# A change to a kernel

A Trainium2 kernel in Tile. Each change is traced through the code before it is run; then its result is given, and at the end why.

## The inputs

From the reference program:

~~~python
D_MODEL = 1024
BATCH = 1
SEQ = 256
DEPTH = 1
HEAD_DIM = 64
MIX_WIDTH = D_MODEL
ATT_HEADS = 8
GDN_HEADS = 8
ATT_WIDTH = ATT_HEADS * HEAD_DIM
GDN_WIDTH = GDN_HEADS * HEAD_DIM
MOBA_BLOCK = 256
MOBA_TOPK = 3
MOBA_QCHUNK = 32
GDN_CHUNK = 64
CONV_WIDTH = 4
D_FF = 4 * D_MODEL
REL_BUCKETS = 32
REL_MAX_EXACT = 16
REL_MAX_DIST = 128
EPS = 1e-6
IN_SIZES = [ATT_WIDTH, ATT_WIDTH, ATT_WIDTH, 3 * GDN_WIDTH, GDN_WIDTH, GDN_HEADS, GDN_HEADS]
IN_COLS = sum(IN_SIZES)
CONV_WIDTH_2 = D_MODEL
CONV_K = 3
RET_HEADS = 4
RET_QK_DIM = D_MODEL // RET_HEADS
RET_V_DIM = 2 * RET_QK_DIM
RET_QK = RET_HEADS * RET_QK_DIM
RET_V = RET_HEADS * RET_V_DIM
CHUNK = 128
ROPE_BASE = 10000.0
D_FF_2 = -(-8 * D_MODEL // (3 * 256)) * 256
IN_SIZES_2 = (CONV_WIDTH_2, CONV_WIDTH_2, CONV_WIDTH_2, RET_QK, RET_QK, RET_V, RET_V, D_MODEL, D_MODEL)
N_IN = sum(IN_SIZES_2)
_drawn_inputs = setup_inputs
def setup_inputs(seed=0):
    out = dict(first_inputs(seed))
    for name, value in second_inputs(seed + 1).items():
        if name != "x":
            out[name + "_2"] = value
    return out
def setup_inputs(seed=0):
    import zlib
    import numpy as np
    out = dict(_drawn_inputs(seed))
    spreads = {}
    factors = {'g_ret_2': 6.306, 'g_ffn_2': 3.732}
    for name, (base, spread) in spreads.items():
        noise = np.random.default_rng([zlib.crc32(name.encode()), seed]).standard_normal(out[name].shape)
        drawn = base * np.exp(spread * noise) if base else spread * noise
        out[name] = __import__('jax').numpy.asarray(drawn.astype(out[name].dtype))
    for name, factor in factors.items():
        out[name] = (out[name] * factor).astype(out[name].dtype)
    return out
~~~

## The kernel

This version passes the check below.

~~~python
import math
from contextlib import ExitStack, contextmanager
import numpy as np
import concourse.bass as bass
import concourse.tile as tile
from concourse import mybir
from concourse._compat import with_exitstack
from concourse.masks import make_identity
F32 = mybir.dt.float32
F32R = mybir.dt.float32r
AF = mybir.ActivationFunctionType
ALU = mybir.AluOpType
AX = mybir.AxisListType
PSUM = bass.MemoryType.PSUM
S = 256
D = 1024
NH = 8
EPS = 1e-6
NEG = -1e30
FF1 = 4096
FF2 = 2816
FUSED = (1,)
OFF = (4, 3)
WT0 = 6
TAIL_DOWN = ((0, 5), (1, 5))
TAIL_FF = 5
TAIL_A = ((0, 4), (1, 4))
TAIL_R = ((0, 3), (1, 3))
TAIL_O = ((0, 5), (1, 5))
YR_OFF = 1
WBUFS = 6
RBUFS = 3
GATE_H = ("sq", "xh", "xh", None, "ln")
GATE_L = ("xs", "xl", "xl", None, "g")
TAIL = 4
FILL = (1.3, 2.6, 3.9, 7.8, 1.3, 2.6, 1.3, 3.9, 3.9, 2.6, 2.6, 7.8, 2.6, 7.8)
BANKS = {"mm": 3, "sd": 3, "at": 2}
SLOTS = {"t": 20, "g": 26, "j": 2, "n": 4, "h": 5, "k": 8}
def shape_constants():
    p = np.arange(128)
    i, c = p % 64, p // 64
    j = np.arange(64)
    f32 = np.float32
    items = {}
    freqs = f32(10000.0) ** (-np.arange(0, 256, 2, dtype=f32) / f32(256))
    ang = np.arange(S, dtype=f32)[None, :] * freqs[:, None].astype(f32)
    items["cos"] = np.cos(ang)
    items["sin"] = np.sin(ang)
    items["tri"] = i[:, None] <= j[None, :]
    items["ones_bd"] = c[:, None] == c[None, :]
    items["ntri"] = -1.0 * ((c[:, None] == c[None, :]) & (p[:, None] <= p[None, :]))
    items["aft"] = (c[:, None] == c[None, :]) & (p[:, None] > p[None, :])
    for s in (16, 32):
        items[f"lev{s}"] = (
            (i[:, None] // (2 * s) == j[None, :] // (2 * s))
            & (i[:, None] % (2 * s) >= s)
            & (j[None, :] % (2 * s) < s)
        )
    items["eye16"] = np.tile((np.arange(16)[:, None] == np.arange(16)[None, :]).reshape(1, 256), (128, 1))
    n = np.arange(S)
    m = np.arange(2)[None, :, None] * 128 + p[:, None, None]
    items["dpos"] = np.maximum(n[None, None, :] - m, 0).reshape(128, -1)
    items["dneg"] = np.maximum(m - n[None, None, :], 0).reshape(128, -1)
    items["rmask"] = (i[:, None] // 16) == np.arange(4)[None, :]
    items["chunk"] = c[:, None] == np.arange(2)[None, :]
    d = np.arange(256)
    big = 16 + (np.log(np.maximum(d, 1).astype(f32) / f32(16)) / f32(math.log(8.0)) * f32(16)).astype(np.int32)
    bucket = np.where(d < 16, d, np.minimum(big, 31))
    hot = np.zeros((128, 256))
    hot[:32] = np.arange(32)[:, None] == bucket[None, :]
    items["hot"] = hot
    order = ("tri", "ones_bd", "ntri", "aft", "chunk", "rmask", "lev16", "lev32", "eye16", "hot",
             "cos", "sin", "dpos", "dneg")
    offs, cols, o = {}, [], 0
    for k in order:
        v = items[k]
        w = v.shape[1]
        if o % 512 + w > 512 or k == "cos":
            cols.append(np.zeros((128, -o % 512), f32))
            o += -o % 512
        offs[k] = (o, w)
        cols.append(v.astype(f32))
        o += w
    return np.ascontiguousarray(np.concatenate(cols, axis=1)), offs
CONST, COFF = shape_constants()
NMIX = COFF["cos"][0] // 512
@with_exitstack
def body(ctx: ExitStack, tc: tile.TileContext, I: dict, cst: bass.AP, out: bass.AP, dbg=None):
    nc = tc.nc
    P = 128
    def dump(name, ap):
        if dbg is not None:
            dbg(name, ap)
    const = ctx.enter_context(tc.tile_pool(name="const", bufs=1))
    wpool = ctx.enter_context(tc.tile_pool(name="wpool", bufs=1))
    xpool = ctx.enter_context(tc.tile_pool(name="xpool", bufs=1))
    small = ctx.enter_context(tc.tile_pool(name="small", bufs=3))
    psum = ctx.enter_context(tc.tile_pool(name="psum", bufs=1, space=PSUM))
    dram = ctx.enter_context(tc.tile_pool(name="dram", bufs=1, space=bass.MemoryType.DRAM))
    uid = [0]
    def nm(s):
        uid[0] += 1
        return f"{s}_{uid[0]}"
    def T2(name, dt=F32, shape=None, tag="t"):
        return xpool.tile(shape or [P, 512], dt, tag=tag, name=nm(name), bufs=SLOTS[tag])
    def G2(name, dt=F32, shape=None):
        return T2(name, dt, shape, "g")
    def T1(name, tag="h"):
        return xpool.tile([P, 256], F32, tag=tag, name=nm(name), bufs=SLOTS[tag])
    def sm(name, n):
        return small.tile([P, n], F32, tag=f"{name}{n}", name=nm(name))
    def bank(tag):
        return psum.tile([P, 512], F32, tag=tag, name=nm(tag), bufs=BANKS[tag])
    def mmps():
        return bank("mm")
    def sdps():
        return bank("sd")
    def atps():
        return bank("at")
    def act(o, i, f, **kw):
        nc.scalar.activation(o, i, f, **kw)
    def tt(o, a, b, op, eng=None):
        (eng or nc.vector).tensor_tensor(o, a, b, op=op)
    def stt(o, a, s, b, op0, op1):
        nc.vector.scalar_tensor_tensor(o, a, s, b, op0=op0, op1=op1)
    MUL, ADD, SUB, MAX = ALU.mult, ALU.add, ALU.subtract, ALU.max
    ones = const.tile([P, P], F32, name="ones")
    nc.vector.memset(ones, 1.0)
    act(ones[:, 0:1], ones[:, 0:1], AF.Square)
    x = xpool.tile([P, 2, D], F32, tag="x", name="x")
    xin = I["x"][0].rearrange("(t p) d -> p t d", p=P)
    def load_x(t):
        for gs in (slice(0, 512), slice(512, D)):
            nc.sync.dma_start(x[:, t, gs], xin[:, t, gs])
    load_x(0)
    last, started = {}, []
    @contextmanager
    def after(what):
        if what in last:
            with tc.issue_after(last[what].ins):
                yield
        else:
            yield
    def row_bcast(name, eng=None):
        a = I[name]
        h = [xpool.tile([P, 512], F32, tag="wb", name=nm("wb"), bufs=4) for _ in range(2)]
        with after("pow"):
            for i in range(2):
                (eng or nc.gpsimd).dma_start(h[i], bass.AP(tensor=a.tensor, offset=a.offset + i * 512,
                                                           ap=[[0, P], [1, 512]]))
        return h
    load_x(1)
    wb_pre = row_bcast("pre_mix_norm", nc.sync)
    ident = const.tile([P, P], F32, name="ident")
    make_identity(nc, ident)
    neghalf = const.tile([P, 32], F32, name="neghalf")
    nc.gpsimd.memset(neghalf, -0.5)
    zero = const.tile([P, 256], F32, name="zero")
    nc.gpsimd.memset(zero, 0.0)
    CT = {}
    def load_consts(first, n):
        for i in range(first, first + n):
            CT[i] = T2("cs") if i else C0
            with after("pow"):
                nc.gpsimd.dma_start(CT[i], cst[:, i * 512:(i + 1) * 512])
    def C(name):
        o, w = COFF[name]
        return CT[o // 512][:, o % 512:o % 512 + w]
    def load_w(w, k0, nk, c0, ncol):
        raw = wpool.tile([P, nk, ncol], F32, tag="raw", name=nm("raw"), bufs=RBUFS)
        nc.sync.dma_start(raw, w[k0 * P:(k0 + nk) * P, c0:c0 + ncol].rearrange("(k p) n -> p k n", p=P))
        H = wpool.tile([P, nk, ncol], F32R, tag="wh", name=nm("wh"), bufs=WBUFS)
        L = wpool.tile([P, nk, ncol], F32R, tag="wl", name=nm("wl"), bufs=WBUFS)
        n = len(started)
        started.append(1)
        with after(GATE_H[n] if n < len(GATE_H) else None):
            act(H, raw, AF.Copy)
        with after(GATE_L[n] if n < len(GATE_L) else None):
            tt(L, raw, H.bitcast(F32), SUB)
        return H, L
    def mm(o, a, b, start=True, stop=True):
        nc.tensor.matmul(o, a, b, start=start, stop=stop)
    def mm3(o, lh, ll, rh, rl, start, stop):
        mm(o, lh, rh, start, False)
        mm(o, lh, rl, False, False)
        mm(o, ll, rh, False, stop)
    class Chan:
        def __init__(self, n, name, tags="tt"):
            self.h, self.l = [], []
            self.grow(n, name, tags)
        def grow(self, n, name, tags):
            self.h += [T2(name + "h", F32R, [P, 2, S], tags[0]) for _ in range(n // 2)]
            self.l += [T2(name + "l", F32R, [P, 2, S], tags[1]) for _ in range(n // 2)]
        def at(self, k, t=None):
            s = slice(0, S) if t is None else slice(t * P, (t + 1) * P)
            return self.h[k // 2][:, k % 2, s], self.l[k // 2][:, k % 2, s]
    def gemm_tok_steps(w, c0, X, evac):
        ps = [mmps() for _ in range(2)]
        for q in range(4):
            H, L = load_w(w, 2 * q, 2, c0, 512)
            for t in range(2):
                for k in range(2):
                    kk = 2 * q + k
                    mm3(ps[t], *X.at(kk, t), H[:, k, :], L[:, k, :], kk == 0, kk == 7)
            if q == 3:
                for t in range(2):
                    evac(t, ps[t])
            yield 2.6
    later = []
    def put_off(f, n):
        later.append([n, f])
    def piece():
        for it in list(later):
            it[0] -= 1
            if it[0] <= 0:
                later.remove(it)
                it[1]()
    def gemm_ch_steps(w, c0, X, evac):
        ps = mmps()
        for f in range(2):
            H, L = load_w(w, 0, 8, c0 + f * P, P)
            o = ps[:, f * 256:(f + 1) * 256]
            for k in range(8):
                XH, XL = X.at(k)
                mm(o, H[:, k, :], XH, k == 0, False)
                mm(o, H[:, k, :], XL, False, False)
                last["step"] = nc.tensor.matmul(o, L[:, k, :], XH, start=False, stop=k == 7)
            if f == 1:
                evac(ps)
            piece()
            yield 2.6
    def gemm_tok(*a):
        for _ in gemm_tok_steps(*a):
            pass
    def gemm_ch(*a):
        for _ in gemm_ch_steps(*a):
            pass
    GS = [slice(0, 512), slice(512, D)]
    class GemmK:
        def __init__(self, w, nk, quarters=False):
            self.w, self.nk, self.k, self.ps, self.held = w, nk, 0, None, {}
            self.cols = GS + [slice(512, 768), slice(768, D)]
            self.parts = ((0, 1), (0, 2, 3) if quarters else (0, 1))
        def load(self, kk):
            if self.ps is None:
                self.ps = [[mmps(), mmps()], [mmps(), atps()]]
                if len(self.parts[1]) == 3:
                    self.ps[1].extend((self.ps[1][1], sdps()))
            if kk not in self.held:
                self.held[kk] = load_w(self.w, kk, 1, 0, D)
            return self.held[kk]
        def use(self, X, kk, t, g):
            H, L = self.load(kk)
            gs = self.cols[g]
            mm3(self.ps[t][g][:, :gs.stop - gs.start], *X.at(kk, t), H[:, 0, gs], L[:, 0, gs],
                kk == 0, kk == self.nk - 1)
        def rows(self, X, t, ks, by_half=False):
            for kk in ks:
                self.load(kk)
            for kk, g in ([(kk, g) for g in self.parts[t] for kk in ks] if by_half
                          else [(kk, g) for kk in ks for g in self.parts[t]]):
                self.use(X, kk, t, g)
        def step(self, X):
            for t in range(2):
                self.rows(X, t, (self.k,))
            self.k += 1
        def finish(self, X, tail=((0, TAIL), (1, TAIL))):
            while self.k < self.nk - sum(c for t, c in tail if t == 0):
                self.step(X)
            at = [self.k, self.k]
            for n, (t, c) in enumerate(tail):
                ks = range(at[t], at[t] + c)
                at[t] += c
                self.rows(X, t, ks, at[t] == self.nk)
            return self.ps
    def gemm_k(w, nk, X, *a):
        return GemmK(w, nk).finish(X, *a)
    def gemm_head(groups, X):
        ps = [[None] * 2 for _ in groups]
        def use(gr, q, t, H, L):
            if q == 0:
                ps[gr][t] = atps() if (gr, t) == (0, 1) else mmps()
            for k in range(2):
                kk = 2 * q + k
                mm3(ps[gr][t], *X.at(kk, t), H[:, k, :], L[:, k, :], kk == 0, kk == 7)
            if q == 3:
                groups[gr][2](t, ps[gr][t])
            piece()
        chunks = [(gr, q) for gr in range(2) for q in range(4)]
        for part in (chunks[:6], chunks[6:]):
            W = [load_w(groups[gr][0], 2 * q, 2, groups[gr][1], 512) for gr, q in part]
            for t in range(2):
                for (gr, q), hl in zip(part, W):
                    use(gr, q, t, *hl)
    def rstd(o, ss, n, dim):
        ms = sm("ms", n)
        nc.vector.tensor_scalar(ms, ss, 1.0 / dim, EPS, op0=MUL, op1=ADD)
        tt(o, ms, neghalf[:, :n], ALU.pow, nc.gpsimd)
    def split_T(ps, X, k0, t, scale=None):
        v = [ps[:, j * 256:(j + 1) * 256].rearrange("p (k n) -> p k n", k=2) for j in range(2)]
        tk = slice(t * P, (t + 1) * P)
        hv = [X.h[k0 // 2 + j][:, :, tk] for j in range(2)]
        lv = [X.l[k0 // 2 + j][:, :, tk] for j in range(2)]
        for j in range(2):
            kw = {} if scale is None else {"scale": scale}
            last["xh"] = nc.scalar.activation(hv[j], v[j], AF.Copy, **kw)
        for j in range(2):
            if scale is None:
                last["xl"] = nc.vector.tensor_tensor(lv[j], v[j], hv[j].bitcast(F32), op=SUB)
            else:
                stt(lv[j], v[j], scale, hv[j].bitcast(F32), MUL, SUB)
    def rms_of(srcs, gate="xs"):
        ss = sm("ss", 2)
        for i in range(2):
            last["sq"] = nc.scalar.activation(T2("junk", tag="j"), srcs[i], AF.Square, scale=1.0 / 32, accum_out=ss[:, i:i + 1])
        ms, r = sm("ms", 1), sm("r", 1)
        with after(gate):
            stt(ms, ss[:, 0:1], EPS, ss[:, 1:2], ADD, ADD)
        last["pow"] = nc.gpsimd.tensor_tensor(r, ms, neghalf[:, :1], op=ALU.pow)
        return r
    def rms_row(xt, wb, fused=False, gate="xs"):
        xs = [T2("xs", tag="n") for _ in range(2)]
        if not fused:
            for i in range(2):
                tt(xs[i], xt[:, GS[i]], wb[i], MUL)
        r = rms_of([xt[:, gs] for gs in GS], gate)
        for i in range(2):
            if fused:
                last["xs"] = nc.vector.scalar_tensor_tensor(xs[i], xt[:, GS[i]], r, wb[i], op0=MUL, op1=MUL)
            else:
                last["xs"] = nc.vector.tensor_scalar(xs[i], xs[i], r, None, op0=MUL)
        return xs
    def rms_T(xt, wb, X, t):
        row_T(rms_row(xt, wb, t in FUSED), X, t)
    def row_T(row, X, t):
        for i, xs in enumerate(row):
            ps = atps() if i else sdps()
            for k in range(4):
                nc.tensor.transpose(ps[:, k * P:(k + 1) * P], xs[:, k * P:(k + 1) * P], ident)
            split_T(ps, X, 4 * i, t)
    def post_norm_add(ps, wb, xt):
        r = rms_of(ps)
        tmp = [T2("pw", tag="n") for _ in range(2)]
        for i in range(2):
            tt(tmp[i], ps[i], wb[i], MUL)
        for i in range(2):
            stt(xt[:, GS[i]], tmp[i], r, xt[:, GS[i]], MUL, ADD)
    xr = [rms_row(x[:, t, :], wb_pre, True, None) for t in range(2)]
    C0 = T2("cs")
    X = Chan(8, "xT")
    for t in range(2):
        row_T(xr[t], X, t)
        last[f"xh{t}"], last[f"xl{t}"] = last["xh"], last["xl"]
    rows = const.tile([P, P], F32, name="rows")
    nc.gpsimd.memset(rows, 0.0)
    gnw_ = I["gdn_norm_w"]
    with after("pow"):
        nc.gpsimd.dma_start(rows[0:48, :], I["conv_w"][0].rearrange("j (f p) -> (j f) p", p=P))
        nc.gpsimd.dma_start(rows[48:72, :], I["w_conv_2"][0].rearrange("j (f p) -> (j f) p", p=P))
        nc.gpsimd.dma_start(rows[72:88, :], I["g_ret_2"][0].rearrange("(f p) -> f p", p=P))
        nc.gpsimd.dma_start(rows[88:89, :], bass.AP(tensor=gnw_.tensor, offset=gnw_.offset, ap=[[0, 2], [1, 64]]))
    chan = const.tile([P, P], F32, name="chan")
    tap1 = lambda j, f: chan[:, j * 12 + f:j * 12 + f + 1]
    tap2 = lambda j, f: chan[:, 48 + j * 8 + f:49 + j * 8 + f]
    gret = lambda f: chan[:, 72 + f:73 + f]
    gnw = chan[:, 88:89]
    def head_scalars(names):
        h = const.tile([P, 8 * 2 if names[0] == "A_log" else 8], F32, name=nm("hs"))
        w = h.shape[1] // 2
        with after("pow"):
            for i, n in enumerate(names):
                a = I[n]
                nc.gpsimd.dma_start(h[:, i * w:(i + 1) * w], bass.AP(tensor=a.tensor, offset=a.offset, ap=[[0, P], [1, w]]))
        return h
    hs = head_scalars(("A_log", "dt_bias"))
    load_consts(0, NMIX)
    def log1p_exp_neg_abs(src, n):
        a, u, w, l, d, rw = (sm("lp" + c, n) for c in "auwldr")
        act(a, src, AF.Abs)
        act(u, a, AF.Exp, scale=-1.0)
        nc.vector.tensor_scalar(w, u, 1.0, None, op0=ADD)
        last["ln"] = nc.scalar.activation(l, w, AF.Ln)
        stt(d, w, -1.0, u, ADD, SUB)
        nc.vector.reciprocal(rw, w)
        tt(d, d, rw, MUL)
        tt(l, l, d, SUB)
        return l
    w_in = I["w_in"][0]
    def h8(ap):
        return ap.rearrange("p (h d) -> p h d", h=8)
    def a4(ap):
        return ap.rearrange("p (a n) -> p a n", a=4)
    def hb(ap):
        return ap[:, :, None].to_broadcast([P, 8, 64])
    def cb(name):
        return C(name)[:, None, :].to_broadcast([P, 8, 64])
    def pe(ap, e):
        return ap.rearrange("p (a e d) -> p a e d", a=4, e=2)[:, :, e, :]
    Y, Z, V = [None] * 6, [None] * 2, [None] * 2
    QT, KT = [None] * 2, [None] * 2
    BIAS, LG, PT = {}, {}, {}
    mix = Chan(0, "mix")
    def qkv(i):
        def conv_evac(ps):
            acc = T2("acc", tag="j")
            y = T2("y", tag="n")
            xp = [ps[:, j * S:(j + 1) * S] for j in range(2)]
            a = [acc[:, j * S:(j + 1) * S] for j in range(2)]
            for j in range(2):
                act(a[j], xp[j], AF.Copy, scale=tap1(3, 2 * i + j))
            for tap, sh in ((2, 1), (1, 2), (0, 3)):
                for j in range(2):
                    stt(a[j][:, sh:], xp[j][:, :S - sh], tap1(tap, 2 * i + j), a[j][:, sh:], MUL, ADD)
            act(y, acc, AF.Silu)
            Y[i] = y.rearrange("p (j n) -> p j n", j=2)
            dump(f"y{i}", y)
        yield from gemm_ch_steps(w_in, 1536 + 256 * i, X, conv_evac)
    def att_in(i):
        def qk_evac(ps):
            s_ = T2("aqk")
            act(s_, ps, AF.Copy)
            (QT if i < 2 else KT)[i % 2] = s_.rearrange("p (a n) -> p a n", a=2)
        yield from gemm_ch_steps(w_in, 256 * i, X, qk_evac)
    def z_in():
        def z_evac(t, ps):
            Z[t] = T2("z")
            act(Z[t], ps, AF.Silu)
        yield from gemm_tok_steps(w_in, 3072, X, z_evac)
    def v_in():
        def v_evac(t, ps):
            V[t] = T2("av")
            act(V[t], ps, AF.Copy)
        yield from gemm_tok_steps(w_in, 1024, X, v_evac)
    vd = dram.tile([8, 512], F32, name="vd")
    def bias_in():
        relT = const.tile([32, 8], F32, name="relT")
        with after("pow"):
            nc.gpsimd.dma_start(relT, I["rel_bias"].rearrange("h b -> b h"))
        vps = sdps()
        mm(vps[:8, :256], relT, C("hot")[:32, :])
        vec = T2("vec", tag="j")
        nc.gpsimd.memset(vec, NEG)
        nc.vector.tensor_copy(vec[:8, 127:383], vps[:8, :256])
        nc.sync.dma_start(vd, vec[:8, :])
    def bias_tile(a, e):
        v = vd[:, :]
        b = T2("bias")
        nc.sync.dma_start(b, bass.AP(tensor=v.tensor, offset=v.offset + (4 * a + e) * 512,
                                       ap=[[1, P], [1024, 2], [1, 256]]))
        BIAS[a, e] = b.rearrange("p (a k) -> p a k", a=2)[:, :, ::-1]
    def logits(a, e):
        er = slice(e * 64, (e + 1) * 64)
        pl0, pl1 = atps(), atps()
        for j in range(2):
            q_, k_ = QT[a][er, j, :], KT[a][er, j, :]
            mm(pl0[:, j * P:(j + 1) * P], q_[:, 0:P], k_[:, 0:P])
            mm(pl1[:, j * S:(j + 1) * S], q_[:, P:S], k_)
        bs = BIAS[a, e]
        lg0, lg1 = T1("lg0", "k"), T2("lg1")
        l0 = lg0.rearrange("p (j k) -> p j k", j=2)
        l1 = lg1.rearrange("p (j k) -> p j k", j=2)
        stt(l0, pl0[:, 0:S].rearrange("p (j k) -> p j k", j=2), 0.125, bs[:, :, P:S], MUL, ADD)
        stt(l1, pl1.rearrange("p (j k) -> p j k", j=2), 0.125, bs, MUL, ADD)
        nm_, sm_, rs_ = sm("nmx", 4), sm("sme", 4), sm("rse", 4)
        nc.vector.tensor_reduce(nm_[:, 0:2], l0, axis=AX.X, op=MAX, negate=True)
        nc.vector.tensor_reduce(nm_[:, 2:4], l1, axis=AX.X, op=MAX, negate=True)
        for j in range(2):
            act(l0[:, j, :], l0[:, j, :], AF.Exp, bias=nm_[:, j:j + 1], accum_out=sm_[:, j:j + 1])
            act(l1[:, j, :], l1[:, j, :], AF.Exp, bias=nm_[:, 2 + j:3 + j], accum_out=sm_[:, 2 + j:3 + j])
        nc.vector.reciprocal(rs_, sm_)
        for j in range(2):
            nc.vector.tensor_scalar(l0[:, j, :], l0[:, j, :], rs_[:, j:j + 1], None, op0=MUL)
            nc.vector.tensor_scalar(l1[:, j, :], l1[:, j, :], rs_[:, 2 + j:3 + j], None, op0=MUL)
        LG[a, e] = l0, l1
        yield 1.3
    def probs_T(a, e):
        l0, l1 = LG[a, e]
        pt0, pt1 = T2("pt0"), T1("pt1", "k")
        pp, pp1 = atps(), atps()
        for j in range(2):
            nc.tensor.transpose(pp[:, j * S:j * S + P], l0[:, j, :], ident)
            nc.tensor.transpose(pp[:, j * S + P:(j + 1) * S], l1[:, j, 0:P], ident)
            nc.tensor.transpose(pp1[:, j * P:(j + 1) * P], l1[:, j, P:S], ident)
        act(pt0, pp, AF.Copy)
        act(pt1, pp1[:, 0:S], AF.Copy)
        PT[a, e] = pt0.rearrange("p (j n) -> p j n", j=2), pt1.rearrange("p (j n) -> p j n", j=2)
        yield 0.7
    def att_out(a):
        mix.grow(2, "mix", "tt")
        po = atps()
        for j in range(2):
            for e in range(2):
                er = slice(e * 64, (e + 1) * 64)
                h = 2 * (2 * a + j) + e
                hc = slice(h * 64, (h + 1) * 64)
                mm(po[er, j * S:(j + 1) * S], V[0][:, hc], PT[a, e][0][:, j, :], True, False)
                mm(po[er, j * S + P:(j + 1) * S], V[1][:, hc], PT[a, e][1][:, j, :], False, True)
        act(mix.h[a], po.rearrange("p (j n) -> p j n", j=2), AF.Copy)
        tt(mix.l[a], po.rearrange("p (j n) -> p j n", j=2), mix.h[a].bitcast(F32), SUB)
        dump(f"oatt{a}", mix.h[a].bitcast(F32).rearrange("p j n -> p (j n)"))
        yield 2.0
    def fill():
        yield from qkv(2)
        yield from qkv(3)
        yield "k"
        yield from qkv(0)
        bias_in()
        yield from qkv(1)
        yield "q"
        yield from qkv(4)
        yield from qkv(5)
        yield "v"
        bias_tile(0, 0)
        yield from att_in(0)
        yield from att_in(2)
        yield from logits(0, 0)
        bias_tile(0, 1)
        yield from att_in(1)
        yield from logits(0, 1)
        bias_tile(1, 0)
        yield from z_in()
        yield "z"
        yield from probs_T(0, 0)
        yield from att_in(3)
        yield from logits(1, 0)
        bias_tile(1, 1)
        yield from probs_T(0, 1)
        yield from v_in()
        yield from logits(1, 1)
        yield from att_out(0)
        yield from probs_T(1, 0)
        yield from w_out_steps(2)
        yield from probs_T(1, 1)
        yield from att_out(1)
    side, passed = fill(), set()
    def go(what):
        while what not in passed if isinstance(what, str) else what > 0:
            c = next(side, None)
            if c is None:
                return
            if isinstance(c, str):
                passed.add(c)
            elif not isinstance(what, str):
                what -= c
    wout = GemmK(I["w_out"][0], 8)
    def w_out_steps(upto):
        while wout.k < upto:
            wout.step(mix)
            yield 2.6
    H, L = load_w(w_in, 0, 8, 3584, 16)
    pab = sdps()
    for k in range(8):
        XH, XL = X.at(k)
        mm(pab[:16, :S], H[:, k, :], XH, k == 0, False)
        mm(pab[:16, :S], H[:, k, :], XL, False, False)
        last["pab"] = nc.tensor.matmul(pab[:16, :S], L[:, k, :], XH, start=False, stop=k == 7)
    go(FILL[0])
    abT = T1("abT")
    last["ab"] = nc.vector.tensor_copy(abT[:16, :S], pab[:16, :S])
    with after("pab"):
        pc = sdps()
        nc.tensor.transpose(pc[:, :P], rows, ident)
    nc.vector.tensor_copy(chan, pc[:, :P])
    pab2 = sdps()
    for t in range(2):
        nc.tensor.transpose(pab2[:, t * 16:(t + 1) * 16], abT[:16, t * P:(t + 1) * P], ident[:16, :16])
    ab = sm("ab", 32)
    nc.vector.tensor_copy(ab, pab2[:, :32])
    ab = ab.rearrange("p (t c) -> p t c", t=2)
    nA = sm("nA", 8)
    with after("xh"):
        act(nA, hs[:, 0:8], AF.Exp)
    xa = sm("xa", 16)
    tt(xa.rearrange("p (t h) -> p t h", t=2), ab[:, :, 0:8], hs[:, None, 8:16].to_broadcast([P, 2, 8]), ADD)
    beta = sm("beta", 16)
    act(beta.rearrange("p (t h) -> p t h", t=2), ab[:, :, 8:16], AF.Exp, scale=-1.0)
    nc.vector.tensor_scalar(beta, beta, 1.0, None, op0=ADD)
    nc.vector.reciprocal(beta, beta)
    sp = log1p_exp_neg_abs(xa, 16)
    stt(sp, xa, 0.0, sp, MAX, ADD)
    g = sm("g", 16)
    last["g"] = nc.vector.scalar_tensor_tensor(
        g.rearrange("p (t h) -> p t h", t=2), sp.rearrange("p (t h) -> p t h", t=2), -1.0,
        nA[:, None, :].to_broadcast([P, 2, 8]), op0=MUL, op1=MUL)
    dump("g", g)
    dump("beta", beta)
    go("k")
    def tile_h(ap, t):
        return ap[:, t * 8:(t + 1) * 8]
    R1 = [G2("R1") for _ in range(2)]
    for t in range(2):
        tt(h8(R1[t]), hb(tile_h(g, t)), cb("tri"), MUL)
    gm = sm("gm", 32)
    tt(gm.rearrange("p (t c h) -> p t c h", t=2, c=2),
       g.rearrange("p (t h) -> p t h", t=2)[:, :, None, :].to_broadcast([P, 2, 2, 8]),
       C("chunk")[:, None, :, None].to_broadcast([P, 2, 2, 8]), MUL)
    EU, EB, EA = [], [], []
    for t in range(2):
        px = sdps()
        mm(px, C("ones_bd"), R1[t], True, False)
        mm(h8(px), C("ntri"), hb(tile_h(g, t)), False, True)
        ea = G2("ea")
        act(ea, px, AF.Abs)
        EA.append(ea)
    pg = sdps()
    mm(pg[:, 0:16], C("ntri"), g)
    mm(pg[:, 16:32], C("aft"), g)
    mm(pg[:, 32:64], ones, gm)
    go(FILL[1])
    def tok_major(i0, t):
        ps = sdps()
        for f in range(4):
            nc.tensor.transpose(ps[:, f * P:(f + 1) * P], Y[i0 + f // 2][:, f % 2, t * P:(t + 1) * P], ident)
        return ps
    def inv_norm(p_, name):
        sq = G2("sq")
        act(sq, p_, AF.Square)
        ss = sm("ss" + name, 8)
        nc.vector.tensor_reduce(ss, h8(sq), axis=AX.X, op=ADD)
        r = sm("rn" + name, 8)
        rstd(r, ss, 8, 1.0)
        return r
    def turned(src):
        ps = sdps()
        for a in range(4):
            nc.tensor.transpose(ps[:, a * P:(a + 1) * P], src[:, a * P:(a + 1) * P], ident)
        return ps
    def pair_products(kt, rt, out, scale):
        ga = sdps(), sdps()
        for c in range(2):
            cr = slice(c * 64, (c + 1) * 64)
            for a in range(4):
                for e in range(2):
                    er = slice(e * 64, (e + 1) * 64)
                    mm(ga[e][cr, a * 64:(a + 1) * 64], a4(kt)[er, a, cr], a4(rt)[er, a, cr])
        for e in range(2):
            tt(pe(out, e), a4(ga[e][:, 0:256]), pe(scale, e), MUL)
    UN, BS = 64 * 65, 16 * 65
    md, td, ud = (dram.tile([128, BS], F32, name=n) for n in ("md", "td", "ud"))
    def in_units(d, t, c):
        d = d[:, :]
        return bass.AP(tensor=d.tensor, offset=d.offset + (16 * t + c) * UN, ap=[[64, 64], [2 * UN, 8], [1, 64]])
    def in_blocks(d):
        d = d[:, :]
        return bass.AP(tensor=d.tensor, offset=d.offset, ap=[[BS, P], [64, 16], [1, 16]])
    KBE, KD, KT_, MM, BL = [], [], [], [], []
    for d in (td, ud):
        nc.sync.dma_start(d[:, :].rearrange("p (r n) -> p r n", r=5),
                          zero[:, None, :208].to_broadcast([P, 5, 208]))
    pk = [tok_major(2, t) for t in range(2)]
    rk = [inv_norm(pk[t], "k") for t in range(2)]
    go(FILL[2])
    kn = [G2("kn") for t in range(2)]
    for t in range(2):
        tt(h8(kn[t]), h8(pk[t]), hb(rk[t]), MUL)
    for t in range(2):
        kt = G2("kt")
        tn = turned(kn[t])
        act(kt, tn, AF.Copy)
        KT_.append(kt)
    for t in range(2):
        ee = G2("ee")
        act(ee, EA[t], AF.Exp, scale=-1.0)
        eb = G2("eb")
        tt(h8(eb), h8(ee), hb(tile_h(beta, t)), MUL, nc.gpsimd)
        eu = G2("eu")
        tt(h8(eu), h8(ee), cb("tri"), MUL, nc.gpsimd)
        EU.append(eu)
        EB.append(eb)
        dump(f"eu{t}", eu)
    EC, ER, GL, FB = sm("ec", 16), sm("er", 16), sm("gl", 32), sm("fb", 16)
    act(EC, pg[:, 0:16], AF.Exp, scale=-1.0)
    act(ER, pg[:, 16:32], AF.Exp)
    act(GL, pg[:, 32:64], AF.Exp)
    tt(FB, beta, EC, MUL)
    go(FILL[3])
    for t in range(2):
        m = G2("m")
        pair_products(KT_[t], KT_[t], m, EB[t])
        MM.append(m)
        for c in range(2):
            nc.sync.dma_start(in_units(md, t, c), h8(m)[c * 64:(c + 1) * 64])
        dump(f"kn{t}", kn[t])
        dump(f"m{t}", m)
    def units(ps, lhs, rhs):
        for h in range(8):
            for c in range(2):
                cr, hc = slice(c * 64, (c + 1) * 64), slice(h * 64, (h + 1) * 64)
                mm(ps[cr, hc], lhs(cr, hc), rhs(cr, hc))
    for t in range(2):
        kbe, kd = G2("kbe"), G2("kd")
        tt(h8(kbe), h8(kn[t]), hb(tile_h(FB, t)), MUL, nc.gpsimd)
        tt(h8(kd), h8(kn[t]), hb(tile_h(ER, t)), MUL, nc.gpsimd)
        KBE.append(kbe)
        KD.append(kd)
    go("q")
    go(FILL[4])
    VB, AT, QDT = [], [], []
    pq = [tok_major(0, t) for t in range(2)]
    rq = [inv_norm(pq[t], "q") for t in range(2)]
    tb_, ub_, mb_, tmp_ = (T1(n) for n in ("tb", "ub", "mb", "tmpb"))
    tb, ub, mb, tmp = (z_.rearrange("p (i j) -> p i j", i=16) for z_ in (tb_, ub_, mb_, tmp_))
    nc.gpsimd.tensor_copy(tb_, C("eye16"))
    nc.sync.dma_start(mb, in_blocks(md))
    for j in range(15):
        n, w = 15 - j, j + 1
        tt(tmp[:, :n, :w], mb[:, j + 1:, j:j + 1].to_broadcast([P, n, w]),
           tb[:, j:j + 1, :w].to_broadcast([P, n, w]), MUL, nc.gpsimd)
        tt(tb[:, j + 1:, :w], tb[:, j + 1:, :w], tmp[:, :n, :w], SUB, nc.gpsimd)
    last["sub"] = nc.gpsimd.tensor_copy(ub, tb.rearrange("p i j -> p j i"))
    nc.sync.dma_start(in_blocks(td), tb)
    nc.sync.dma_start(in_blocks(ud), ub)
    for t in range(2):
        bl = []
        for s in (16, 32):
            b = G2("b")
            with after("sub"):
                tt(h8(b), h8(MM[t]), cb(f"lev{s}"), MUL, nc.gpsimd)
            bl.append(b)
        BL.append(bl)
    go(FILL[5])
    qn, qd = [G2("qn") for t in range(2)], [G2("qd") for t in range(2)]
    for t in range(2):
        fq, fqd = sm("fq", 8), sm("fqd", 8)
        nc.vector.tensor_scalar(fq, rq[t], 0.125, None, op0=MUL)
        tt(fqd, fq, tile_h(EC, t), MUL)
        tt(h8(qn[t]), h8(pq[t]), hb(fq), MUL)
        tt(h8(qd[t]), h8(pq[t]), hb(fqd), MUL)
        dump(f"qn{t}", qn[t])
    qt = []
    for t in range(2):
        qt.append(G2("qt"))
        tn = turned(qn[t])
        act(qt[t], tn, AF.Copy)
        QDT.append(G2("qdt"))
        tn = turned(qd[t])
        act(QDT[t], tn, AF.Copy)
    go(FILL[6])
    for t in range(2):
        at = G2("at")
        pair_products(KT_[t], qt[t], at, EU[t])
        AT.append(at)
        dump(f"at{t}", at)
    go("v")
    go(FILL[7])
    for t in range(2):
        vb = G2("vb")
        tv = tok_major(4, t)
        tt(h8(vb), h8(tv), hb(beta[:, t * 8:(t + 1) * 8]), MUL)
        VB.append(vb)
    go(FILL[8])
    U, T = [None] * 2, [None] * 2
    for t in range(2):
        T[t], U[t] = G2("T"), G2("U")
        for d, o in ((ud, U[t]), (td, T[t])):
            for c in range(2):
                nc.sync.dma_start(h8(o)[c * 64:(c + 1) * 64], in_units(d, t, c))
        dump(f"u16{t}", U[t])
    go(FILL[9])
    for si, s in enumerate((16, 32)):
        q, pt = [None] * 2, [None] * 2
        for t in range(2):
            ps = sdps()
            b, u0 = BL[t][si], U[t]
            units(ps, lambda cr, hc: b[cr, hc], lambda cr, hc: u0[cr, hc])
            q[t] = G2("Q")
            act(q[t], ps, AF.Copy)
        go(FILL[10])
        tn = [None] * 2
        for t in range(2):
            qq, t0 = q[t], T[t]
            if s < 32:
                pt = sdps()
                units(pt, lambda cr, hc: qq[cr, hc], lambda cr, hc: t0[cr, hc])
                tn[t] = G2("T")
                tt(tn[t], t0, pt, SUB)
        for t in range(2):
            qq, t0, u0 = q[t], T[t], U[t]
            pu = sdps()
            units(pu, lambda cr, hc: t0[cr, hc], lambda cr, hc: qq[cr, hc])
            U[t] = G2("U")
            tt(U[t], u0, pu, SUB)
        T = tn
        go(FILL[11])
    for t in range(2):
        dump(f"u{t}", U[t])
    USB, WT = [], []
    for t in range(2):
        pu = sdps()
        units(pu, lambda cr, hc: U[t][cr, hc], lambda cr, hc: VB[t][cr, hc])
        us = G2("us")
        act(us, pu, AF.Copy)
        wt = G2("wt")
        for c in range(2):
            cr = slice(c * 64, (c + 1) * 64)
            pw = sdps()
            for h in range(8):
                hc = slice(h * 64, (h + 1) * 64)
                e, a = h % 2, h // 2
                mm(pw[e * 64:(e + 1) * 64, a * 64:(a + 1) * 64], KBE[t][cr, hc], U[t][cr, hc])
            act(wt[:, c * 256:(c + 1) * 256], pw[:, :256], AF.Copy)
        USB.append(us)
        WT.append(wt.rearrange("p (c a n) -> p c a n", c=2, a=4))
        dump(f"us{t}", us)
        dump(f"wt{t}", wt)
    go("z")
    mixg = Chan(4, "mixg", "gg")
    ST = [G2("st") for _ in range(2)]
    for s_ in ST:
        nc.gpsimd.memset(s_, 0.0)
    def gdn_out(t, po):
        sq = G2("sq")
        act(sq, po, AF.Square)
        ss = sm("oss", 8)
        nc.vector.tensor_reduce(ss, h8(sq), axis=AX.X, op=ADD)
        ro = sm("ro", 8)
        rstd(ro, ss, 8, 64)
        og = G2("og")
        tt(h8(og), h8(po), hb(ro), MUL)
        tt(og, og, Z[t], MUL)
        dump(f"og{t}", og)
        yield
        split_T(turned(og), mixg, 0, t, gnw)
        yield
    late = iter(())
    for t in range(2):
        po = sdps()
        vn = USB[t]
        for c in range(2):
            n = 2 * t + c
            cr = slice(c * 64, (c + 1) * 64)
            So, Sn = ST[(n + 1) % 2], ST[n % 2]
            if n > 0:
                pw = sdps()
                for a in range(4):
                    ac = slice(a * P, (a + 1) * P)
                    mm(pw[cr, ac], WT[t][:, c, a, :], So[:, ac])
                tt(vn[cr, :], vn[cr, :], pw[cr, :], SUB)
                go(FILL[12])
                next(late, None)
            if n < 3:
                pst = sdps()
                for a in range(4):
                    ac = slice(a * P, (a + 1) * P)
                    mm(pst[:, ac], KD[t][cr, ac], vn[cr, ac])
                for e in range(2):
                    er = slice(e * 64, (e + 1) * 64)
                    dv = lambda ap: ap[er, :].rearrange("p (a e d) -> p a e d", a=4, e=2)[:, :, e, :]
                    if n == 0:
                        nc.vector.tensor_copy(dv(Sn), dv(pst))
                    else:
                        glv = GL[er, t * 16 + c * 8:t * 16 + (c + 1) * 8].rearrange("p (a e) -> p a e", e=2)[:, :, e:e + 1]
                        tt(dv(Sn), dv(So), glv.to_broadcast([64, 4, 64]), MUL, nc.gpsimd)
                        tt(dv(Sn), dv(Sn), dv(pst), ADD)
            for a in range(4):
                ac = slice(a * P, (a + 1) * P)
                if n > 0:
                    mm(po[cr, ac], QDT[t][:, a * P + c * 64:a * P + (c + 1) * 64], So[:, ac], True, False)
                for e in range(2):
                    hc = slice((2 * a + e) * 64, (2 * a + e + 1) * 64)
                    mm(po[cr, hc], AT[t][cr, hc], vn[cr, hc], n == 0, n == 0 or e == 1)
            if n < 3:
                go(FILL[13])
                next(late, None)
        late = gdn_out(t, po)
    next(late)
    go(1e9)
    mix.h += mixg.h
    mix.l += mixg.l
    wout.rows(mix, 0, range(wout.k, WT0))
    next(late)
    wout.rows(mix, 0, range(WT0, 8), True)
    wout.rows(mix, 1, range(wout.k, 8))
    ps = wout.ps
    wb1, wb2 = row_bcast("post_mix_norm"), row_bcast("pre_mlp_norm")
    X = Chan(8, "xT")
    for t in range(2):
        post_norm_add(ps[t], wb1, x[:, t, :])
        rms_T(x[:, t, :], wb2, X, t)
    dump("x1", x[:, 0, :])
    hid = Chan(28, "hid", "gt")
    hid.grow(4, "hid", "gg")
    def up_tok(c):
        def evac(t, ps):
            r, hf = G2("relu"), G2("hf")
            act(r, ps, AF.Relu)
            stt(hf, ps, 0.0, r, MAX, MUL)
            put_off(lambda: split_T(turned(hf), hid, 4 * c, t), OFF[0] + t)
        return I["w_up"][0], 512 * c, evac
    gemm_head([up_tok(0), up_tok(1)], X)
    for i in range(4, 16):
        def up_evac(ps, i=i):
            r, hf = G2("relu"), G2("hf")
            act(r, ps, AF.Relu)
            stt(hf, ps, 0.0, r, MAX, MUL)
            hv = hf.rearrange("p (j n) -> p j n", j=2)
            act(hid.h[i], hv, AF.Copy)
            tt(hid.l[i], hv, hid.h[i].bitcast(F32), SUB)
        gemm_ch(I["w_up"][0], 256 * i, X, up_evac)
    load_consts(NMIX, 3)
    dl = head_scalars(("dec_f_2", "dec_b_2"))
    lg = sm("lg", 8)
    lp = log1p_exp_neg_abs(dl, 8)
    stt(lg, dl, 0.0, lp, ALU.min, SUB)
    DEC = []
    for h in range(4):
        dd = T2("dec")
        nc.vector.tensor_scalar(dd, C("dneg"), lg[:, 4 + h:5 + h], None, op0=MUL)
        stt(dd, C("dpos"), lg[:, h:h + 1], dd, MUL, ADD)
        act(dd, dd, AF.Exp)
        DEC.append(dd)
    ps = gemm_k(I["w_down"][0], 32, hid, TAIL_DOWN)
    wb1, wb2 = row_bcast("post_mlp_norm"), row_bcast("g_mix_2")
    X = Chan(8, "xT")
    for t in range(2):
        post_norm_add(ps[t], wb1, x[:, t, :])
        rms_T(x[:, t, :], wb2, X, t)
    dump("x2", x[:, 0, :])
    w2 = I["w_in_2"][0]
    VH = [[None] * 4 for _ in range(2)]
    VL = [[None] * 4 for _ in range(2)]
    def v_in2(h):
        def evac(t, ps):
            VH[t][h], VL[t][h] = G2("vh", F32R), G2("vl", F32R)
            act(VH[t][h], ps, AF.Copy)
            tt(VL[t][h], ps, VH[t][h].bitcast(F32), SUB)
        return w2, 5120 + 512 * h, evac
    gemm_head([v_in2(0), v_in2(1)], X)
    def cos2(n):
        return C(n)[:, None, :].to_broadcast([P, 2, S])
    QR, KR = [], []
    for i in range(8):
        def rot_evac(ps, i=i):
            v = ps.rearrange("p (j n) -> p j n", j=2)
            a_, b_, r_ = T2("ra"), T2("rb"), G2("rot")
            av, bv, rv = (z_.rearrange("p (j n) -> p j n", j=2) for z_ in (a_, b_, r_))
            tt(av, v, cos2("cos"), MUL)
            tt(bv, v, cos2("sin"), MUL)
            tt(rv[:, 0, :], av[:, 0, :], bv[:, 1, :], SUB)
            tt(rv[:, 1, :], bv[:, 0, :], av[:, 1, :], ADD)
            rh, rl = (T2 if i < 4 else G2)("roth", F32R), G2("rotl", F32R)
            act(rh, r_, AF.Copy)
            tt(rl, r_, rh.bitcast(F32), SUB, nc.gpsimd)
            (QR if i < 4 else KR).append([z_.rearrange("p (j n) -> p j n", j=2) for z_ in (rh, rl)])
            dump(f"rot{i}", r_)
        gemm_ch(w2, 3072 + 256 * i, X, rot_evac)
    gemm_tok(*v_in2(2)[:2], X, v_in2(2)[2])
    PH, PL = [], []
    for h in range(4):
        ps = sdps()
        for m in range(2):
            for k in range(2):
                mp = slice(m * P, (m + 1) * P)
                mm3(ps[:, m * S:(m + 1) * S], *(a[:, k, mp] for a in KR[h]), *(a[:, k, :] for a in QR[h]),
                    k == 0, k == 1)
        pf, ph, pl = T2("pf"), T2("ph", F32R), T2("pl", F32R)
        stt(pf, ps, 0.0625, DEC[h], MUL, MUL)
        act(ph, pf, AF.Copy)
        tt(pl, pf, ph.bitcast(F32), SUB)
        PH.append(ph)
        PL.append(pl)
    gemm_tok(*v_in2(3)[:2], X, v_in2(3)[2])
    RN = [[None] * 4 for _ in range(2)]
    yr = Chan(0, "yr", "tg")
    def yr_T(h):
        yr.grow(4, "yr", "tg")
        for j in range(2):
            ps = sdps()
            for i in range(2):
                f = 2 * j + i
                for t in range(2):
                    nc.tensor.transpose(ps[:, i * S + t * P:i * S + (t + 1) * P],
                                        RN[t][h][:, f * P:(f + 1) * P], ident)
            for i in range(2):
                f = 4 * h + 2 * j + i
                v = ps[:, i * S:(i + 1) * S]
                hv, lv = yr.at(f)
                act(hv, v, AF.Copy, scale=gret(f))
                stt(lv, v, gret(f), hv.bitcast(F32), MUL, SUB)
    for h in range(4):
        for t in range(2):
            ps = sdps()
            for m in range(2):
                o = m * S + t * P
                mm3(ps, PH[h][:, o:o + P], PL[h][:, o:o + P], VH[m][h], VL[m][h], m == 0, m == 1)
            st = sm("bst", 6)
            nc.vector.bn_stats(out=st, in_=ps)
            mv = sm("bmv", 2)
            nc.vector.bn_aggr(out=mv, in_=st)
            r, nb = sm("lnr", 1), sm("lnb", 1)
            rstd(r, mv[:, 1:2], 1, 1.0)
            stt(nb, mv[:, 0:1], -1.0, r, MUL, MUL)
            RN[t][h] = T2("rn")
            act(RN[t][h], ps, AF.Identity, scale=r, bias=nb)
            dump(f"rn{t}{h}", RN[t][h])
        def sw_evac(t, ps, h=h):
            s_ = G2("sw")
            act(s_, ps, AF.Silu)
            tt(RN[t][h], RN[t][h], s_, MUL)
        gemm_tok(w2, 7168 + 512 * h, X, sw_evac)
        if h:
            yr_T(h - 1)
    put_off(lambda: yr_T(3), YR_OFF)
    cv = Chan(8, "cv")
    for i in range(4):
        xc = G2("xc")
        gemm_ch(w2, 256 * i, X, lambda ps: act(xc, ps, AF.Copy))
        u = xpool.tile([P, 2, S + 2], F32, tag="cu", name=nm("cu"), bufs=2)
        with after("pow"):
            nc.gpsimd.memset(u, 0.0)
        xv = xc.rearrange("p (j n) -> p j n", j=2)
        gemm_ch(w2, 2048 + 256 * i, X,
                lambda ps: tt(u[:, :, 1:S + 1], ps.rearrange("p (j n) -> p j n", j=2), xv, MUL))
        acc = G2("cacc")
        for j in range(2):
            f = 2 * i + j
            a = acc[:, j * S:(j + 1) * S]
            nc.vector.tensor_scalar(a, u[:, j, 0:S], tap2(0, f), None, op0=MUL)
            for tap in (1, 2):
                stt(a, u[:, j, tap:tap + S], tap2(tap, f), a, MUL, ADD)
        def gb_evac(ps, i=i, acc=acc):
            yf = G2("cy")
            tt(yf, ps, acc, MUL)
            yv = yf.rearrange("p (j n) -> p j n", j=2)
            act(cv.h[i], yv, AF.Copy)
            tt(cv.l[i], yv, cv.h[i].bitcast(F32), SUB)
            dump(f"cy{i}", yf)
        gemm_ch(w2, 1024 + 256 * i, X, gb_evac)
    GT = [[None] * 4 for _ in range(2)]
    for i in range(4):
        def gate_evac(t, ps, i=i):
            GT[t][i] = G2("gt")
            act(GT[t][i], ps, AF.Tanh, scale=0.5)
        gemm_tok(w2, 9216 + 512 * i, X, gate_evac)
    ps = gemm_k(I["w_a_out_2"][0], 8, cv, TAIL_A)
    MA = [[None] * 2 for _ in range(2)]
    for t in range(2):
        for i in range(2):
            MA[t][i] = T2("ma", tag="n")
            stt(MA[t][i], GT[t][i], 1.0, ps[t][i], ADD, MUL)
    ps = gemm_k(I["w_r_out_2"][0], 16, yr, TAIL_R)
    mg = Chan(8, "mg")
    for t in range(2):
        for i in range(2):
            mr = G2("mr")
            stt(mr, GT[t][2 + i], 1.0, ps[t][i], ADD, MUL)
            tt(mr, mr, MA[t][i], ADD)
            pt = sdps()
            for k in range(4):
                nc.tensor.transpose(pt[:, k * P:(k + 1) * P], mr[:, k * P:(k + 1) * P], ident)
            split_T(pt, mg, 4 * i, t, 0.5)
    ps = gemm_k(I["w_o_2"][0], 8, mg, TAIL_O)
    wb1, wb2 = row_bcast("g_ffn_2"), row_bcast("g_final_2")
    X = Chan(8, "xT")
    for t in range(2):
        for i in range(2):
            gs = slice(i * 512, (i + 1) * 512)
            tt(x[:, t, gs], ps[t][i], x[:, t, gs], ADD)
        rms_T(x[:, t, :], wb1, X, t)
    dump("x3", x[:, 0, :])
    hid = Chan(22, "hid", "gt")
    SG = [None] * 2
    def gate_tok(t, ps):
        SG[t] = G2("sg")
        act(SG[t], ps, AF.Silu)
    def ff_tok(t, ps):
        hf = G2("hf")
        tt(hf, ps, SG[t], MUL)
        put_off(lambda: split_T(turned(hf), hid, 0, t), OFF[1] + t)
    gemm_head([(I["w_ff_gate_2"][0], 0, gate_tok), (I["w_ff_up_2"][0], 0, ff_tok)], X)
    for i in range(2, 11):
        sg = G2("sg")
        gemm_ch(I["w_ff_gate_2"][0], 256 * i, X, lambda ps: act(sg, ps, AF.Silu))
        def ff_evac(ps, i=i, sg=sg):
            hf = G2("hf")
            tt(hf, ps, sg, MUL)
            hv = hf.rearrange("p (j n) -> p j n", j=2)
            act(hid.h[i], hv, AF.Copy)
            tt(hid.l[i], hv, hid.h[i].bitcast(F32), SUB)
        gemm_ch(I["w_ff_up_2"][0], 256 * i, X, ff_evac)
    down = GemmK(I["w_ff_down_2"][0], 22, True)
    while down.k < 22 - TAIL_FF:
        down.step(hid)
    end = range(down.k, 22)
    down.rows(hid, 0, end, True)
    ps = down.ps
    for i in range(2):
        tt(x[:, 0, GS[i]], ps[0][i], x[:, 0, GS[i]], ADD)
    for i, xs in enumerate(rms_row(x[:, 0, :], wb2)):
        nc.sync.dma_start(out[0, 0:P, GS[i]], xs)
    down.rows(hid, 1, end, True)
    ss = sm("sse", 3)
    es = [T2("xs", tag="n") for _ in range(2)]
    for n, g in enumerate(down.parts[1]):
        gs = down.cols[g]
        w = gs.stop - gs.start
        xt, cols = x[:, 1, gs], slice(gs.start % 512, gs.start % 512 + w)
        tt(xt, ps[1][g][:, :w], xt, ADD)
        act(T2("junk", tag="j")[:, :w], xt, AF.Square, scale=1.0 / 32, accum_out=ss[:, n:n + 1])
        tt(es[n > 0][:, cols], xt, wb2[n > 0][:, cols], MUL)
        if n == 1:
            ms = sm("mse", 2)
            stt(ms[:, 0:1], ss[:, 0:1], EPS, ss[:, 1:2], ADD, ADD)
    tt(ms[:, 1:2], ms[:, 0:1], ss[:, 2:3], ADD)
    r = sm("r", 1)
    tt(r, ms[:, 1:2], neghalf[:, :1], ALU.pow, nc.gpsimd)
    nc.vector.tensor_scalar(es[0], es[0], r, None, op0=MUL)
    act(es[1], es[1], AF.Copy, scale=r)
    nc.sync.dma_start(out[0, P:S, GS[0]], es[0])
    nc.scalar.dma_start(out[0, P:S, GS[1]], es[1])
_INS = [
    "x", "w_in", "w_out", "conv_w", "A_log", "dt_bias", "gdn_norm_w", "rel_bias", "pre_mix_norm", "post_mix_norm",
    "pre_mlp_norm", "post_mlp_norm", "w_up", "w_down", "g_mix_2", "w_in_2", "w_conv_2", "dec_f_2", "dec_b_2",
    "g_ret_2", "w_a_out_2", "w_r_out_2", "w_o_2", "g_ffn_2", "w_ff_gate_2", "w_ff_up_2", "w_ff_down_2", "g_final_2",
]
_OUTS = [((1, 256, 1024), "float32")]
def kernel(**inputs):
    import numpy as _np
    import concourse.bacc as _bacc
    import concourse.tile as _tile
    from concourse import mybir as _mybir
    from concourse.bass_utils import run_bass_kernel_spmd as _run
    nc = _bacc.Bacc("TRN2", target_bir_lowering=False, num_devices=1)
    arrays, args = {}, {}
    for name in _INS:
        a = _np.ascontiguousarray(inputs[name])
        arrays[f"in_{name}_dram"] = a
        args[name] = nc.dram_tensor(f"in_{name}_dram", a.shape, _mybir.dt.from_np(a.dtype), kind="ExternalInput").ap()
    arrays["in_const_dram"] = CONST
    cst = nc.dram_tensor("in_const_dram", CONST.shape, F32, kind="ExternalInput").ap()
    outs = [
        nc.dram_tensor(f"out_{i}_dram", shape, _mybir.dt.from_np(_np.dtype(dtype)), kind="ExternalOutput").ap()
        for i, (shape, dtype) in enumerate(_OUTS)
    ]
    with _tile.TileContext(nc) as tc:
        body(tc, args, cst, outs[0])
    r = _run(nc, [arrays], core_ids=[0])
    got = tuple(r.results[0][f"out_{i}_dram"] for i in range(len(_OUTS)))
    return got[0]
~~~

## The check

Each version is built for the chip and then run in the instruction-level simulator with its race detector on. The run must end, and the outputs must be finite and agree with the reference within bounds. A version can fail by a data race, a semaphore race, a deadlock, NaN or inf, wrong values, a read of memory that it has not written, or a refusal by the build. The simulator fills memory that was never written with NaN and refuses most reads of bytes that still belong to an earlier tile. Tile gives a tile its slot at its first write; tiles of one tag take their slots in the order in which the code first writes them, while other ready work may be reordered; a deadlock over slots is found when the kernel is built. The race detector takes semaphore waits and drains, with what follows from them, as order. Queue order serves between TensorE's matmuls and transposes, except in the row-tile case below; on another engine it does not order a compute instruction's write after an earlier compute instruction's read, whatever the distance. It also counts as data races, when nothing orders them, two engines on one PSUM bank and 32-partition quadrant, reads included; two matmuls from different row tiles of one tiling mode into one bank and quadrant; and two Pool instructions in which different Q7 cores both read or both write the same 16 partitions, the cores being counted from each operand's start partition. A wait on an engine's compute instruction covers its earlier compute instructions. Most reads of SBUF or PSUM bytes last written under another tensor's name are refused, padding included.

## Change 1, to the kernel above

~~~diff
--- before.py
+++ after.py
@@ -448,18 +448,29 @@
         nc.sync.dma_start(b, bass.AP(tensor=v.tensor, offset=v.offset + (4 * a + e) * 512,
                                        ap=[[1, P], [1024, 2], [1, 256]]))
         BIAS[a, e] = b.rearrange("p (a k) -> p a k", a=2)[:, :, ::-1]
+    LP = {}
+    def logits_mm(a):
+        pl0, pl1 = atps(), (atps(), mmps())
+        for lo in (True, False):
+            for j in range(2):
+                for e in range(2):
+                    er = slice(e * 64, (e + 1) * 64)
+                    q_, k_ = QT[a][er, j, :], KT[a][er, j, :]
+                    if lo:
+                        mm(pl0[:, e * S + j * P:e * S + (j + 1) * P], q_[:, 0:P], k_[:, 0:P])
+                    else:
+                        mm(pl1[e][:, j * S:(j + 1) * S], q_[:, P:S], k_)
+        for e in range(2):
+            LP[a, e] = pl0[:, e * S:(e + 1) * S], pl1[e]
     def logits(a, e):
-        er = slice(e * 64, (e + 1) * 64)
-        pl0, pl1 = atps(), atps()
-        for j in range(2):
-            q_, k_ = QT[a][er, j, :], KT[a][er, j, :]
-            mm(pl0[:, j * P:(j + 1) * P], q_[:, 0:P], k_[:, 0:P])
-            mm(pl1[:, j * S:(j + 1) * S], q_[:, P:S], k_)
+        if e == 0:
+            logits_mm(a)
+        pl0, pl1 = LP[a, e]
         bs = BIAS[a, e]
         lg0, lg1 = T1("lg0", "k"), T2("lg1")
         l0 = lg0.rearrange("p (j k) -> p j k", j=2)
         l1 = lg1.rearrange("p (j k) -> p j k", j=2)
-        stt(l0, pl0[:, 0:S].rearrange("p (j k) -> p j k", j=2), 0.125, bs[:, :, P:S], MUL, ADD)
+        stt(l0, pl0.rearrange("p (j k) -> p j k", j=2), 0.125, bs[:, :, P:S], MUL, ADD)
         stt(l1, pl1.rearrange("p (j k) -> p j k", j=2), 0.125, bs, MUL, ADD)
         nm_, sm_, rs_ = sm("nmx", 4), sm("sme", 4), sm("rse", 4)
         nc.vector.tensor_reduce(nm_[:, 0:2], l0, axis=AX.X, op=MAX, negate=True)
@@ -513,20 +524,20 @@
         bias_tile(0, 0)
         yield from att_in(0)
         yield from att_in(2)
+        bias_tile(0, 1)
         yield from logits(0, 0)
-        bias_tile(0, 1)
+        yield from logits(0, 1)
         yield from att_in(1)
-        yield from logits(0, 1)
         bias_tile(1, 0)
         yield from z_in()
         yield "z"
         yield from probs_T(0, 0)
         yield from att_in(3)
+        bias_tile(1, 1)
         yield from logits(1, 0)
-        bias_tile(1, 1)
+        yield from logits(1, 1)
         yield from probs_T(0, 1)
         yield from v_in()
-        yield from logits(1, 1)
         yield from att_out(0)
         yield from probs_T(1, 0)
         yield from w_out_steps(2)
~~~

### Trace

1. The diff, hunk by hunk.
   - New `LP` and `logits_mm(a)`: three PSUM banks, `pl0` and `pl1[0]` on tag "at" (2 slots) and `pl1[1]` on tag "mm" (3 slots). `pl0` now holds both values of `e`: columns 0 to 255 for e=0 and 256 to 511 for e=1.
   - `logits(a, e)`: it calls `logits_mm` at e=0, reads `LP`, and takes `pl0` already cut to 256 columns.
   - `fill()`: `bias_tile(0, 1)` and `bias_tile(1, 1)` move one step up, and `logits(·, 1)` follows `logits(·, 0)` directly. Tags "t", "k" and the small pool are touched in a new order.

2. Names and moved reads. `QT[0]` and `KT[0]` are set by `att_in(0)` and `att_in(2)`, which run before `logits(0, 0)`. `QT[1]` comes from `att_in(1)` and `KT[1]` from `att_in(3)`, both before `logits(1, 0)`. The evacuation `act(s_, ps, AF.Copy)` writes all 512 columns. `BIAS[0, 1]` and `BIAS[1, 1]` are set before the calls that read them, and `LP[a, 1]` is set by the e=0 call. Nothing is read before it is written under its own name.

3. Columns and values. For a=0, `pl0[:, e * S + j * P:...]` gives (j0,e0) 0:128, (j0,e1) 256:384, (j1,e0) 128:256, (j1,e1) 384:512. The ranges are disjoint and fill the bank. `pl1[e]` gets columns 0:256 and 256:512. The reader takes `pl0[:, e * S:(e + 1) * S]` with j inside, so the layout matches. Each matmul has `start=True, stop=True` and is complete in itself, so a `first_mm` that clears the bank's bits costs nothing here: the bits go, the data stays, and nothing accumulates afterwards. Values would be right if the writes were ordered.

4. Does the third bank or the longer hold on "at" deadlock? When `logits_mm(0)` runs, the fill generator has finished `att_in(2)`, whose "mm" bank is read by its evacuation. `GemmK` takes its banks only at `w_out_steps(2)`, after both logits pairs. `pl0` and `pl1[0]` take the two "at" slots and `pl1[1]` one "mm" slot. They are freed by VectorE `stt` instructions, whose inputs are the biases and these banks. No circle shows in the printed lines.

5. Tag "t" has 20 slots. Just before `lg1` of (1,1) is first written, the live tiles are: X 8, constants 3 at most, `QT[1]` and `KT[1]` 2, Z 2, `pt0` of (0,0) 1, `lg1` of (0,1) 1, two biases 2, `lg1` of (1,0) 1. That makes 20 if the `hot` constant were still held. It is not: `hot` starts the third 512-column piece alone and its last read is in `bias_in`. The count is 19, and `BIAS[1, 0]` is freed by the (1,0) `stt` as well. Tag "k" has at most four `lg0` or `pt1` tiles live out of 8. The slots suffice.

6. Which part of the PE array does each new matmul use? The operands are `QT[a][er, j, :]` and `KT[a][er, j, :]` with `er = slice(e * 64, (e + 1) * 64)`, so K is 64. At e=0 they start at SBUF partition 0, at e=1 at partition 64. The Trainium skill's TensorE page says that the row tile follows where `lhsT` and `rhs` start. Hence e=0 is row tile 0 and e=1 is row tile 64, of one 64-row mode. The output of both covers partitions 0 to 127, all four quadrants.

7. First trips of the loop with `lo` true:
   - j=0, e=0: row tile 0 writes `pl0` columns 0:128.
   - j=0, e=1: row tile 64 writes `pl0` columns 256:384.
   - j=1, e=0: row tile 0 writes `pl0` 128:256.
   - j=1, e=1: row tile 64 writes `pl0` 384:512.

   So consecutive TensorE instructions from different row tiles write the same 2 KiB bank in the same quadrants. Disjoint columns do not help: the Trainium skill's PSUM page says different row tiles may not access one bank at the same time, that software must synchronise them, and that two such TensorE writes on one bank and quadrant raise the collision error.

8. Does anything order trip (0, e0) before (0, e1)? Both need the same `QT[0]` and `KT[0]` tiles, so the second has no new cross-engine wait. No reader lies between them: the first reader of `pl0` is the `stt(l0, ...)` after all eight matmuls. Tile gives these two TensorE instructions, on one bank of one tile, queue order only, and the check does not accept queue order across row tiles of one tiling mode in one bank and quadrant. No line closes it. The loop order in fact alternates the tiles.

9. Was this conflict present before? The removed lines gave each call its own `pl0, pl1 = atps(), atps()` with a single `er`, so every bank saw one row tile, and a slot passed to the next `e` only after VectorE had read it. That reader was the order between row tiles. The change removes it for `pl0`. `pair_products` likewise uses `ga[e]`, one bank per row tile, and `units` pairs row half `cr` with output half `cr`, so quadrants differ.

10. The other half of the loop: `pl1[e]` alternates row tiles too, but `pl1[0]` is an "at" bank and `pl1[1]` an "mm" bank, and each gets one row tile only. The single fault in the matmuls is `pl0`. It recurs for a=1.

11. VectorE reads of `pl0` in `logits(a, 0)` come after all TensorE writes of that bank, the e=1 ones included, since same-bank pairs of two engines are serialised within a tensor. The later `stt` for e=1 is on the same engine as the first, and both only read. `stt` takes one PSUM input and one SBUF input, which is legal.

12. Weighing. The slot counts, names, columns and values close. The row-tile conflict in `pl0` is present on every schedule, since nothing stands between the alternating writes, and it is met at `logits(0, 0)`. Should it not be reported, the values would be right. The forecast is a data race on a PSUM bank between two matmuls from row tiles 0 and 64.

Verdict before the run: it fails with a data race (chance of passing: 4 in 100).

### Result

The version failed with a data race.

~~~text
PsumBankConflict: PSUM bank conflict (core 0): PE WRITE(at_213_1132) and the earlier PE WRITE(at_213_1132) both use PSUM bank 3, partitions 0-31, and nothing orders them: the earlier instruction is PE instruction #492 and engine PE is only synchronized with PE instructions through #491. PSUM collision: two Tensor Engine matmuls from different row tiles (stationary operands at SBUF partitions 0 and 64, tiling mode 64x128) write the same PSUM bank quadrant (partitions 0-127 and 0-127) without ordering. The PE array runs different row tiles of one tiling mode concurrently; on trn2 this is NRT error 1004 (PSUM_COLLISION) at 4 or more fp32 columns per matmul and silently wrong sums at 1-2 columns.
Prior Instruction I-1135 :  PE Matmult wait:S[Activation_49]>=73 out=[dt.float32@at_213_1132_set:[[512, 128], [1, 128]]] in=[dt.float32@aqk_211_1128_set:[[512, 64], [1, 128]], dt.float32@aqk_199_1051_set:[[512, 64], [1, 128]]] start_tensor_calc=True stop_tensor_calc=True tile_size=(64, 128) tile_position=(0, 0) 
Current Instruction I-1136 :  PE Matmult out=[dt.float32@at_213_1132_set+256:[[512, 128], [1, 128]]] in=[dt.float32@aqk_211_1128_set+32768:[[512, 64], [1, 128]], dt.float32@aqk_199_1051_set+32768:[[512, 64], [1, 128]]] start_tensor_calc=True stop_tensor_calc=True tile_size=(64, 128) tile_position=(64, 0) 
~~~

## Trying a fix

Steps 6 to 8 found it. Instructions I-1135 and I-1136, the first two `lo` trips, write at_213_1132 at columns 0 and 256 from row tiles 0 and 64. A repair needs one `pl0` bank per `e`; a second "mm" slot supplies it and keeps the interleaving.

~~~diff
--- before.py
+++ after.py
@@ -451,5 +451,5 @@
     LP = {}
     def logits_mm(a):
-        pl0, pl1 = atps(), (atps(), mmps())
+        pl0, pl1 = (atps(), mmps()), (atps(), mmps())
         for lo in (True, False):
             for j in range(2):
@@ -458,9 +458,9 @@
                     q_, k_ = QT[a][er, j, :], KT[a][er, j, :]
                     if lo:
-                        mm(pl0[:, e * S + j * P:e * S + (j + 1) * P], q_[:, 0:P], k_[:, 0:P])
+                        mm(pl0[e][:, j * P:(j + 1) * P], q_[:, 0:P], k_[:, 0:P])
                     else:
                         mm(pl1[e][:, j * S:(j + 1) * S], q_[:, P:S], k_)
         for e in range(2):
-            LP[a, e] = pl0[:, e * S:(e + 1) * S], pl1[e]
+            LP[a, e] = pl0[e][:, 0:S], pl1[e]
     def logits(a, e):
         if e == 0:
~~~

Each logits bank now sees one row tile, for both values of `a`; consecutive writes from rows 0 and 64 go to different banks. The pair holds two "at" and two of three "mm" slots until its `stt` reads. No `GemmK` or unfinished projection holds "mm" there, and later projections wait only for those reads. The tag "t" count of 19 is unchanged. A slot circle is the remaining risk, and a small one. Chance of passing: 91 in 100.

The patched version passed the check.

The run confirms that the patched version builds and shows no race in the simulator; it was not run on a chip. The patch cures the fault: `pl0[e]` gives each row tile its own bank, with no wait added between the matmuls of the two row tiles and with the interleaving kept. A bank per `e` is not the only repair, as the try has it: a wait between the writes of the two row tiles would order them too, as the wait for VectorE's read did before the change. It gives up the packing of both `pl0` halves in one bank, so a pair holds four banks instead of three. The printed code shows no other place to mend.

## Why change 1 failed

The deciding rule stands in the Trainium skill's PSUM page: matmuls from different row tiles may not write one bank and quadrant at once, and software must order them. Before the change each call had its own banks and one `er`, and VectorE's read came before a slot's next use. By that page a chip is harmed too: each matmul here has 128 or more columns. No chip run is shown.

The trace in hindsight. The forecast was right. Steps 6 to 8 decided it, and the message confirms their first pair and the missing wait. The recounted column ranges (0:128, 256:384, 128:256, 384:512) and the count of 19 tiles on tag "t" hold. The recurrence for a=1 in step 10 was not reached in the failing run. That the build produced a program settles the slot and deadlock doubts of steps 4 and 5, since a deadlock over slots is found when the kernel is built. The pass of the patched version covers the same tile order on tags "t" and "k", with one more "mm" bank held.

To carry over. When a change interleaves matmuls from different row tiles of one tiling mode, such as K=64 matmuls whose operands start at partitions 0 and 64, check that they write different PSUM banks or different 32-partition quadrants, or that a wait or an explicit drain orders the writes. Disjoint columns and TensorE queue order do not separate them.
